# A change to a kernel

A Trainium2 kernel in Tile. Each change is traced through the code before it is run; then its result is given, and at the end why.

## The inputs

From the reference program:

~~~python
D_MODEL = 1024
BATCH = 1
SEQ = 1024
DEPTH = 2
CTX_LEN = 256
GRID_W = 64
CHUNK = 64
EPS = 1e-6
MLSTM_HEAD_DIM = 128
MLSTM_WIDTH = D_MODEL // 2
MLSTM_HEADS = MLSTM_WIDTH // MLSTM_HEAD_DIM
S5_WIDTH = D_MODEL - MLSTM_WIDTH
S5_GROUP = 16
S5_GROUPS = S5_WIDTH // S5_GROUP
S5_STATE = 64
GDN_HEAD_DIM = 128
GDN_WIDTH = D_MODEL
GDN_HEADS = GDN_WIDTH // GDN_HEAD_DIM
FFN_HIDDEN = ((8 * D_MODEL + 3 * 256 - 1) // (3 * 256)) * 256
EVEN_IN = 4 * MLSTM_WIDTH + 4 * MLSTM_HEADS + S5_WIDTH
ODD_IN = 4 * GDN_WIDTH + 4 * GDN_HEADS
kernel_name = "hybrid_mlstm_s5_gdn_prefix_dit"
~~~

The reference program's inputs, by name, type and shape:

~~~text
x: float32 [1, 1024, 1024]
c: float32 [1, 1024]
ctx: float32 [1, 256, 1024]
c_ctx: float32 [1024]
ada_w: float32 [2, 1024, 6144]
ada_b: float32 [2, 6144]
norm1_w: float32 [2, 1024]
norm2_w: float32 [2, 1024]
ffn_w1: float32 [2, 1024, 2816]
ffn_w3: float32 [2, 1024, 2816]
ffn_w2: float32 [2, 2816, 1024]
final_norm_w: float32 [1024]
ev_w_in: float32 [1, 1024, 2576]
ev_i_bias: float32 [1, 2, 4]
ev_f_bias: float32 [1, 2, 4]
ev_head_norm_w: float32 [1, 512]
ev_lam_re: float32 [1, 2, 32, 64]
ev_lam_im: float32 [1, 2, 32, 64]
ev_log_dt: float32 [1, 2, 32]
ev_b_re: float32 [1, 2, 32, 64, 16]
ev_b_im: float32 [1, 2, 32, 64, 16]
ev_c_re: float32 [1, 2, 32, 16, 64]
ev_c_im: float32 [1, 2, 32, 16, 64]
ev_d: float32 [1, 512]
ev_w_glu: float32 [1, 512, 1024]
ev_w_out: float32 [1, 1024, 1024]
od_w_in: float32 [1, 1024, 4128]
od_conv_w: float32 [1, 3, 3, 1, 3072]
od_a_log: float32 [1, 2, 8]
od_dt_bias: float32 [1, 2, 8]
od_head_norm_w: float32 [1, 1024]
od_w_out: float32 [1, 1024, 1024]
~~~

## The kernel

This version passes the check below. Parts that the changes do not touch are left out, as marked.

~~~python
from contextlib import ExitStack
import concourse.bass as bass
import concourse.tile as tile
from concourse import mybir
F32 = mybir.dt.float32
F32R = mybir.dt.float32r
BF16 = mybir.dt.bfloat16
I32 = mybir.dt.int32
AF = mybir.ActivationFunctionType
ALU = mybir.AluOpType
AX = mybir.AxisListType
PSUM = bass.MemoryType.PSUM
DRAM = bass.MemoryType.DRAM
P = 128
D = 1024
KB = D // P
NCTX = 256
NLAT = 1024
T = NCTX + NLAT
NCH = T // P
CHUNKS = [(0, 256), (256, 512), (768, 512)]
EPS = 1e-6
BIG = -1.0e30
FFN = 2816
HP = 400
Y1, Y2, Y3, Y4, Y5 = 3, 4, 3, 1, 2
N1, N2, N3, M2 = 40, 45, 68, 12
W1, W2, NI, NJ, NP, NK, NQ, NR = 1, 2, 2, 2, 4, 2, 10, 8
self_end = object()
class Kernel:
    def __init__(self, tc, ins, out, dumps=None, stop=None):
        self.tc = tc
        self.nc = tc.nc
        self.ins = ins
        self.out = out
        self.dumps = dumps or {}
        self.stop = stop
    def dump(self, name, ap):
        if name in self.dumps:
            self.nc.sync.dma_start(out=self.dumps[name], in_=ap)
    def pool(self, name, bufs=1, space=None, st=None, other=False):
        if other:
            self.tc.swap_default_side()
            try:
                return self.pool(name, bufs, space, st)
            finally:
                self.tc.swap_default_side()
        kw = {} if space is None else {"space": space}
        if space is not DRAM:
            kw["reuse_waits"] = "tile"
        return (st or self.ctx).enter_context(self.tc.tile_pool(name=name, bufs=bufs, **kw))
    def tri(self, out, fill_keep, fill_else, base, chan, step, op):
        nc = self.nc
        nc.gpsimd.memset(out, fill_keep)
        nc.gpsimd.affine_select(out=out, in_=out, pattern=[[step, out.shape[-1]]], compare_op=op,
                                fill=fill_else, base=base, channel_multiplier=chan)
    def constants(self):
        nc, c = self.nc, self.const
        self.ident = c.tile([P, P], F32, name="ident")
        self.tri(self.ident, 0.0, 1.0, 0, 1, -1, ALU.not_equal)
        self.ones = c.tile([P, P], F32, name="ones")
        nc.vector.memset(self.ones, 1.0)
    def rsqrt(self, out, v, pool, shape, iters=3):
        nc = self.nc
        t = pool.tile(shape, I32, name="rs_i")
        nc.vector.tensor_scalar(out=t, in0=v.bitcast(I32), scalar1=1, scalar2=None,
                                op0=ALU.logical_shift_right)
        nc.vector.tensor_scalar(out=out.bitcast(I32), in0=t, scalar1=-1.0, scalar2=float(0x5F3759DF),
                                op0=ALU.mult, op1=ALU.add)
        a = pool.tile(shape, F32, name="rs_a")
        for _ in range(iters):
# ... lines 72 to 78 stand in the diff
        raw = self.wraw.tile([P, KB * P], F32, name="w_raw")[:, :kb * m].rearrange("p (k n) -> p k n", n=m)
# ... lines 80 to 87 stand in the diff
    def mm3(self, ps, lhs, rhs, first, last):
        (lh, ll), (rh, rl) = lhs, rhs
        mm = self.nc.tensor.matmul
        mm(ps, lh, rh, start=first, stop=False)
        mm(ps, lh, rl, start=False, stop=False)
        mm(ps, ll, rh, start=False, stop=last)
    def dense(self, w, rhs, kb, n, c0=0, order=None, mid=0):
        ps = self.psd.tile([P, 512], F32, name="pd")
        for j, k in enumerate(order or range(kb)):
            if mid and j == kb // 2:
                self.pull(mid)
            self.mm3(ps[:, :n], (w[0][:, k, c0:c0 + P], w[1][:, k, c0:c0 + P]), rhs(k), j == 0, j == kb - 1)
        return ps[:, :n]
    def cond_vectors(self, cp):
        nc, ins = self.nc, self.ins
        rows = cp.tile([16, P], F32, name="c_rows")
        nc.sync.dma_start(out=rows[0:8], in_=ins["c"].rearrange("b (k p) -> (b k) p", p=P))
        nc.sync.dma_start(out=rows[8:16], in_=ins["c_ctx"].rearrange("(k p) -> k p", p=P))
        th = cp.tile([16, P], F32, name="c_th")
        nc.scalar.activation(out=th, in_=rows, func=AF.Tanh, scale=0.5)
        nc.vector.scalar_tensor_tensor(out=th, in0=th, scalar=1.0, in1=rows, op0=ALU.add, op1=ALU.mult)
        ps = self.psm.tile([P, 512], F32, name="c_ps", tag="pm")
        nc.tensor.transpose(ps[:, :16], th, self.ident[:16, :16])
        self.svec = self.const.tile([P, KB, 32], F32, name="svec")
        nc.vector.memset(self.svec, 0.0)
        nc.vector.tensor_scalar(out=self.svec[:, :, 0:2], in0=ps[:, :16].rearrange("p (v k) -> p k v", v=2),
                                scalar1=0.5, scalar2=None, op0=ALU.mult)
        self.mod = self.const.tile([P, 2, 48, 2], F32, name="mod")
        self.amod = self.const.tile([P, 2, 2, KB, 2], F32, name="amod")
    def cond_columns(self, cp):
        nc, ins = self.nc, self.ins
        self.adab = self.const.tile([P, 2, 48], F32, name="adab")
        for i in range(2):
            br = cp.tile([48, P], F32, name=f"b_rows{i}")
            nc.sync.dma_start(out=br, in_=ins["ada_b"][i].rearrange("(k p) -> k p", p=P))
            pb = self.psm.tile([P, 512], F32, name="b_ps", tag="pm")
            nc.tensor.transpose(pb[:, :48], br, self.ident[:48, :48])
            nc.vector.tensor_copy(self.adab[:, i], pb[:, :48])
        nr = cp.tile([64, P], F32, name="n_rows")
        nc.sync.dma_start(out=nr[0:16], in_=ins["norm1_w"].rearrange("i (k p) -> (i k) p", p=P))
        nc.sync.dma_start(out=nr[16:32], in_=ins["norm2_w"].rearrange("i (k p) -> (i k) p", p=P))
        nc.sync.dma_start(out=nr[32:36], in_=ins["ev_head_norm_w"].rearrange("i (k p) -> (i k) p", p=P))
        nc.sync.dma_start(out=nr[36:40], in_=ins["ev_d"].rearrange("i (k p) -> (i k) p", p=P))
        nc.sync.dma_start(out=nr[40:48], in_=ins["od_head_norm_w"].rearrange("i (k p) -> (i k) p", p=P))
        pn = self.psm.tile([P, 512], F32, name="n_ps", tag="pm")
        nc.tensor.transpose(pn[:, :48], nr[:48], self.ident[:48, :48])
        self.ncols = self.const.tile([P, 48], F32, name="ncols")
        nc.vector.tensor_copy(self.ncols, pn[:, :48])
        self.hnw = self.const.tile([P, 4], F32, name="hnw")
        nc.vector.tensor_scalar(out=self.hnw, in0=self.ncols[:, 32:36], scalar1=0.5, scalar2=None, op0=ALU.mult)
    def cond_steps(self, i, m):
        nc = self.nc
        w = self.ins["ada_w"][i]
        ps = self.psm.tile([P, 512], F32, name="a_ps", tag="pm")
        for k in range(KB):
            raw = self.araw.tile([P, D], F32, name="a_raw", tag="a_raw")
            self.last_load = nc.sync.dma_start(out=raw, in_=w[k * P:(k + 1) * P, m * D:(m + 1) * D]).ins
            for j in range(4):
                nc.tensor.matmul(ps[32 * j:32 * j + 32, :256], self.svec[:, k], raw[:, j * 256:(j + 1) * 256],
                                 start=(k == 0), stop=(k == KB - 1), tile_position=(0, 32 * j))
            if k < KB - 1:
                yield
        sb = self.small.tile([P, 256], F32, name="a_sb", bufs=1)
        nc.vector.tensor_copy(sb, ps[:, :256])
        pt = self.psm.tile([P, 512], F32, name="a_pt", tag="pm")
        for h in range(2):
            nc.tensor.transpose(pt[:, h * P:(h + 1) * P], sb[:, h * P:(h + 1) * P], self.ident)
        src = pt[:, :256].rearrange("p (h j r) -> p j h r", h=2, r=32)[:, :, :, 0:2]
        dst = self.mod[:, i, m * 8:(m + 1) * 8].rearrange("p (j h) v -> p j h v", h=2)
        bias = self.adab[:, i, m * 8:(m + 1) * 8].rearrange("p (j h) -> p j h", h=2).unsqueeze(3)
        nc.vector.tensor_tensor(out=dst, in0=src, in1=bias.to_broadcast([P, 4, 2, 2]), op=ALU.add)
        if m in (1, 4):
            s = m // 4
            nw = self.ncols[:, 16 * s + 8 * i:16 * s + 8 * i + 8].unsqueeze(2).to_broadcast([P, 8, 2])
            nc.vector.scalar_tensor_tensor(out=self.amod[:, i, s], in0=self.mod[:, i, m * 8:(m + 1) * 8], scalar=1.0,
                                           in1=nw, op0=ALU.add, op1=ALU.mult)
# ... lines 164 to 167 left out
    def norm_rstd(self, ssum_cols, n, scale=1.0 / D):
# ... lines 169 to 179 left out
    def norm_feed(self, key, b, x, first=0, last=KB - 1):
# ... lines 181 to 190 left out
        if b == last:
            self.sums[key].append(sq)
# ... lines 193 to 200 left out
    def acts(self, ci):
        n = CHUNKS[ci][1]
        return tuple(self.hy.tile([P, KB, n], F32R, name=f"h{p}{ci}") for p in "hl")
    def norm_part(self, i, s, ci, o, n, hs, rstd=None):
# ... lines 205 to 217 left out
        last = None
        for b in range(KB):
# ... lines 220 to 223 left out
            if last is not None:
                low(b - 1, last)
            last = tmp
            yield
        low(KB - 1, last)
    side = iter(())
    def pull(self, n=1):
        for _ in range(n):
            if next(self.side, self_end) is self_end:
                return
    def set_side(self, pieces):
        for _ in self.side:
# ... lines 236 to 253 left out
    def load_x(self, hs):
# ... lines 255 to 257 left out
        junk = hs[2][1].rearrange("p k t -> p (k t)")[:, :D]
        for ci, (t0, n) in enumerate(CHUNKS):
            xt = self.xp.tile([P, KB, n], F32, name=f"x{ci}")
            self.x.append(xt)
            src = self.ins["ctx"][0] if ci == 0 else self.ins["x"][0]
            r0 = 0 if ci == 0 else t0 - NCTX
            for j in range(n // P):
                raw = self.araw.tile([P, D], F32, name="x_raw", tag="a_raw")
                self.last_load = nc.sync.dma_start(out=raw, in_=src[r0 + j * P:r0 + (j + 1) * P, :]).ins
# ... lines 267 to 279 left out
    FWD = list(range(NCH))
    BWD = [1, 0] + list(range(NCH - 1, 1, -1))
    def even_consts(self):
        nc, c = self.nc, self.const
        self.cum = []
        for r in range(2):
# ... lines 286 to 289 left out
            self.cum.append(m)
# ... lines 291 to 293 left out
        for r in range(2):
# ... lines 295 to 300 left out
            self.maskb.append(mb)
# ... lines 302 to 327 left out
    def mlstm_gate_rows(self, hs, gp):
        nc, ins = self.nc, self.ins
# ... lines 330 to 332 left out
        hi, lo = (self.wsp.tile([P, KB * P], F32R, name=f"w_{x}").rearrange("p (k n) -> p k n", n=P) for x in ("hi", "lo"))
        for w in (hi, lo):
            nc.vector.memset(w.bitcast(F32), 0.0)
        raw4 = raw.rearrange("p k (g h) -> p k g h", h=4)
        hi4 = hi.rearrange("p k (g x) -> p k g x", x=32)[:, :, :, 0:4]
        lo4 = lo.rearrange("p k (g x) -> p k g x", x=32)[:, :, :, 0:4]
# ... lines 339 to 346 left out
        for ci, (t0, n) in enumerate(CHUNKS):
            ps = self.dense((hi, lo), lambda k: (hs[ci][0][:, k], hs[ci][1][:, k]), KB, n)
            nc.scalar.activation(out=grow[:, t0:t0 + n], in_=ps, func=AF.Identity, bias=bias)
            yield
    def mlstm_gates(self, gk):
# ... lines 352 to 405 left out
        d0 = gp.tile([64, NCH, P], F32, name="g_d0", tag="g_d0")
        nc.gpsimd.memset(d0, 0.0)
        nc.vector.tensor_copy(d0[0:32, 1:10, 0], ftr[0:32, 0:9])
        nc.vector.tensor_copy(d0[32:64, 0:1, P - 1], ftr[32:64, 1:2])
        nc.vector.tensor_copy(d0[32:64, 9:10, P - 1], ftr[32:64, 0:1])
        nc.vector.tensor_copy(d0[32:64, 2:9, P - 1], ftr[32:64, 3:10])
        d0f = d0.rearrange("p c t -> p (c t)")
# ... lines 413 to 465 left out
    def mlstm_load(self, h, t, dp, wp):
        nc = self.nc
        def load(nm, i, p):
            t[nm] = p.tile([P, T], F32, name=nm)
            return nc.sync.dma_start(out=t[nm], in_=self.p_dr[4 * h + i]).ins
        self.last_load = load("vT", 2, wp)
        with self.tc.issue_after(self.last_load):
            load("kT", 1, dp)
            load("qT", 0, dp)
            load("so", 3, dp)
    def mlstm_states(self, h, t, dp, wp):
# ... lines 477 to 480 left out
        kd = [wp.tile([P, NCH, P], F32, name=f"kd{r}") for r in range(2)]
# ... lines 482 to 506 left out
    def mlstm_weights(self, g, t, u, sp):
# ... lines 508 to 518 left out
        for r in range(2):
# ... lines 520 to 529 left out
            u["e"].append(e)
# ... lines 531 to 580 left out
    def mlstm_outputs(self, dp, wp, sp):
        ts = [{} for _ in range(4)]
        us = [{} for _ in self.GROUPS]
        states = iter(())
        self.mlstm_load(0, ts[0], dp, wp)
        yield from self.mlstm_states(0, ts[0], dp, wp)
        n = len(self.GROUPS)
        for i in range(n + 3):
            parts = []
            if 0 < i <= n:
                g = self.GROUPS[i - 1]
                parts.append((self.mlstm_heads(g, ts[g[0]], us[i - 1], sp), g[2] + 1))
            if i < n:
                g = self.GROUPS[i]
                parts.append((self.mlstm_weights(g, ts[g[0]], us[i], sp), 3))
                if i % 3 and g[0] < 3:
                    parts.append((self.take(states, 6), 6))
# ... lines 598 to 601 left out
            if i < n and i % 3 == 0 and g[0] < 4:
                h = self.GROUPS[i][0] + 1
                if h < 4:
                    self.mlstm_load(h, ts[h], dp, wp)
                    states = self.mlstm_states(h, ts[h], dp, wp)
# ... lines 607 to 611 left out
    def take(gen, n):
        for _ in range(n):
# ... lines 614 to 616 left out
    def emit(self, *streams):
        for _ in self.merge(streams):
# ... lines 619 to 626 left out
    def take(gen, n):
        for _ in range(n):
# ... lines 629 to 631 left out
    def run_pieces(self, *streams):
        with self.tc.manual_schedule(engines={mybir.EngineType.PE}):
            for _ in self.merge(streams):
                pass
    @staticmethod
    def merge(streams):
        turns = sorted(((j + 0.5) / n, i) for i, (_, n) in enumerate(streams) for j in range(n))
        for _, i in turns:
            if next(streams[i][0], self_end) is not self_end:
                yield
        for g, _ in streams:
# ... lines 643 to 646 left out
        nc, ins = self.nc, self.ins
# ... lines 648 to 762 left out
        nc, ins, k = self.nc, self.ins, self.s5k
# ... lines 764 to 874 left out
    def s5_inputs(self, hs, mp, wu):
        nc = self.nc
        w_in = self.ins["ev_w_in"][0]
        load = lambda ub: self.load_w(w_in, 0, KB, 2064 + ub * P, pool=wu if ub == 2 else None)
        self.u_dr = self.dr.tile([512, 8, self.C5], F32, name="u_dr")
        ws = [load(ub) for ub in range(3)]
        yield
        for ub, ci in [(ub, ci) for ci in range(3) for ub in range(3)] + [(3, ci) for ci in range(3)]:
            if ub == 3 and ci == 0:
                ws.append(load(3))
            t0, n = CHUNKS[ci]
            ps = self.dense(ws[ub], lambda k: (hs[ci][0][:, k], hs[ci][1][:, k]), KB, n)
# ... lines 887 to 974 left out
    def entry(self, hs, mp, keep, st):
        nc = self.nc
        norms = []
        def norm(ci):
            t0, n = CHUNKS[ci]
            rstd = self.norm_rstd(self.ssq[:, t0 // P:(t0 + n) // P], n // P)
            norms.append(self.norm_part(0, 0, ci, 0, n, hs[ci], rstd))
            emit(norms[ci], 2)
        def emit(gen, n=1000):
            for _ in self.take(gen, n):
# ... lines 985 to 1012 left out
        with self.tc.issue_after(self.last_load):
            for ci, (t0, n) in enumerate(CHUNKS):
                nc.sync.dma_start(out=self.x_dr[:, :, t0:t0 + n].rearrange("k p t -> p k t"), in_=self.x[ci])
        return u_in
    def mlstm_project(self, hs, mp):
# ... lines 1018 to 1020 left out
        for h in range(4):
            for i, (f, sc) in ((1, (AF.Copy, 128.0 ** -0.5)), (2, (AF.Copy, 1.0)), (0, (AF.Copy, 1.0)), (3, (AF.Tanh, 0.5))):
                w = self.load_w(w_in, 0, KB, i * 512 + h * P)
                for ci, (t0, n) in enumerate(CHUNKS):
# ... lines 1025 to 1029 left out
    def s5_glu(self, st):
# ... lines 1031 to 1043 left out
        for m in range(4):
            w = self.load_w(wg, 0, 4, (m * P, 512 + m * P))
# ... lines 1046 to 1053 left out
                nc.vector.scalar_tensor_tensor(out=bo[:, :, s0:s0 + ns].rearrange("p c s -> p s c"), in0=th[:, :ns * C].rearrange("p (s c) -> p s c", c=C),
                                               scalar=1.0, in1=pa.rearrange("p (s c) -> p s c", c=C), op0=ALU.add, op1=ALU.mult)
                if s0 == 6:
                    nc.sync.dma_start(out=self.ydr[4 + m], in_=bo.rearrange("p c s -> p (c s)"))
                yield
    def open_y(self, chunks):
        self.hst, self.yst = ExitStack(), ExitStack()
        self.hy = self.pool("hy", 1, st=self.hst)
        self.oq = self.pool("oq", 4, st=self.yst)
        self.ys = {ci: self.acts(ci) for ci in chunks}
    def load_y(self, k, scale):
        nc = self.nc
        t1 = T - NLAT if 0 not in self.ys else 0
        raw = self.oq.tile([P, T], F32, name="y_raw")
        nc.sync.dma_start(out=raw[:, t1:], in_=self.ydr[k, :, t1:])
        for ci, (yh, yl) in self.ys.items():
            y = raw[:, CHUNKS[ci][0]:CHUNKS[ci][0] + CHUNKS[ci][1]]
            nc.scalar.activation(out=yh[:, k], in_=y, func=AF.Copy, scale=scale)
            nc.vector.scalar_tensor_tensor(out=yl[:, k], in0=y, scalar=scale, in1=yh[:, k].bitcast(F32), op0=ALU.mult, op1=ALU.subtract)
    def out_proj(self, i, w_out, chunks, st, first, after):
        nc = self.nc
        self.yst.close()
        wr = self.pool("wr", KB // 2, st=st)
        ys = self.ys
        for ci in chunks:
            self.x[ci] = self.xp.tile([P, KB, CHUNKS[ci][1]], F32, name=f"x{ci}")
        for d in range(0, KB, 2):
            for ci in chunks:
                t0, n = CHUNKS[ci]
                nc.sync.dma_start(out=self.x[ci][:, d:d + 2], in_=self.x_dr[d:d + 2, :, t0:t0 + n].rearrange("k p t -> p k t"))
        def update(d, ci, ps):
            g = self.mod[:, i, 16 + d, (1 if ci == 0 else 0):(2 if ci == 0 else 1)]
            xd = self.x[ci][:, d]
            nc.vector.scalar_tensor_tensor(out=xd, in0=ps, scalar=g, in1=xd, op0=ALU.mult, op1=ALU.add)
            self.norm_feed((ci, 0), d, xd)
        def block(d, w, ci, mid=0):
            update(d, ci, self.dense(w, lambda k: (ys[ci][0][:, k], ys[ci][1][:, k]), KB, CHUNKS[ci][1], mid=mid))
        half = KB // 2
        with self.tc.manual_schedule(engines={mybir.EngineType.PE}):
            ws = [self.load_w(w_out, 0, KB, d * P) for d in range(2)]
            ps = {}
            for ks in (range(KB - 1), (KB - 1,)):
                for d, w in enumerate(ws):
                    for ci in chunks:
                        n = CHUNKS[ci][1]
                        if (d, ci) not in ps:
                            pool, tag = (self.psd, "pd") if len(ps) < 4 else (self.psm, "pm")
                            ps[d, ci] = pool.tile([P, 512], F32, name="po", tag=tag)[:, :n]
                        for k in ks:
                            self.mm3(ps[d, ci], (w[0][:, k], w[1][:, k]), (ys[ci][0][:, k], ys[ci][1][:, k]), k == 0, k == KB - 1)
                        if k == KB - 1:
                            update(d, ci, ps[d, ci])
            for d in range(2, half):
                w = self.load_w(w_out, 0, KB, d * P)
                for ci in chunks:
                    block(d, w, ci)
        ws = [self.load_w(w_out, 0, KB, d * P, pool=wr) for d in range(half, KB)]
        first()
        self.order.enter_context(self.in_order())
        for ci in chunks:
            for d in range(half, KB):
                block(d, ws[d - half], ci, 1 if d == half else 2)
                self.pull(1 if d == half else 2)
            self.set_side(after(ci))
    def ffn_load(self, i, m):
        return [self.load_w(self.ins[w][i], 0, KB, m * P) for w in ("ffn_w1", "ffn_w3")]
    def ffn(self, i, chunks, hs, w0, st, cond, unit, after, ready):
        nc, ins = self.nc, self.ins
        w2 = ins["ffn_w2"][i]
        G = 2 if i == 0 else 3
# ... lines 1124 to 1131 stand in the diff
            gl = gp.tile([P, nt], F32R, name="g_lo")
            for ci in chunks:
                t0, n = CHUNKS[ci][0] - T + nt, CHUNKS[ci][1]
                rhs = lambda k: (hs[ci][0][:, k], hs[ci][1][:, k])
                p1 = self.dense(w[0], rhs, KB, n, mid=mid)
                self.pull(mid)
                p3 = self.dense(w[1], rhs, KB, n, mid=4 * mid)
                self.pull(5 * mid)
                th = self.ntmp.tile([P, 512], F32, name="ntmp")
                nc.scalar.activation(out=th[:, :n], in_=p1, func=AF.Tanh, scale=0.5)
                nc.vector.scalar_tensor_tensor(out=th[:, :n], in0=th[:, :n], scalar=1.0, in1=p1, op0=ALU.add, op1=ALU.mult)
                nc.vector.tensor_tensor(out=th[:, :n], in0=th[:, :n], in1=p3, op=ALU.mult)
                nc.scalar.activation(out=gh[:, t0:t0 + n], in_=th[:, :n], func=AF.Copy, scale=0.5)
                nc.vector.scalar_tensor_tensor(out=gl[:, t0:t0 + n], in0=th[:, :n], scalar=0.5, in1=gh[:, t0:t0 + n].bitcast(F32),
                                               op0=ALU.mult, op1=ALU.subtract)
            gates[m] = (gh, gl)
        def down_block(ms, w, d, c0, ci, o, n):
            t0 = CHUNKS[ci][0] - T + nt + o
            rhs = lambda k: (gates[ms[k]][0][:, t0:t0 + n], gates[ms[k]][1][:, t0:t0 + n])
            ps = self.dense(w, rhs, len(ms), n, c0)
            g = self.mod[:, i, 40 + d, (1 if ci == 0 else 0):(2 if ci == 0 else 1)]
# ... lines 1153 to 1159 stand in the diff
                    for d in range(nw):
# ... lines 1161 to 1180 stand in the diff
        def more(m):
            up(m, self.ffn_load(i, m))
            for _ in range(4):
                next(cond, None)
        for gi, ms in enumerate(groups):
            for m in ms[1:]:
                more(m)
            if gi + 1 < len(groups):
                more(groups[gi + 1][0])
            down(ms, gi + 1 == len(groups))
    def layer0(self):
        self.x_dr = self.dr.tile([KB, P, T], F32, name="x_dr")
        self.ydr = self.dr.tile([KB, P, T], F32, name="ydr")
        so = ExitStack()
        self.even_consts()
        mg = self.pool("mg", 1, st=so)
        s5, sg = ExitStack(), ExitStack()
        with ExitStack() as s0:
            sk = ExitStack()
            self.hy = self.pool("hp", 1, st=s0)
            mp = self.pool("mp", 2, st=s0)
            gr = self.pool("mgr", 1, st=s0)
            self.s5k = self.pool("s5q", 1, st=sk)
            hs = [self.acts(ci) for ci in range(3)]
            with ExitStack() as s1:
                self.xp = self.pool("xp", 1, st=s1)
                self.araw = self.pool("araw", 3, st=s1)
                self.ntmp = self.pool("ntmp", 2, st=s1)
                order = ExitStack()
# ... lines 1210 to 1216 stand in the diff
            work = self.chain(u_in, rows, self.take(proj, NI))
            self.emit((self.take(work, W1), W1), (self.s5_inputs_outputs(), 5))
            self.emit((self.take(work, W2), W2))
            self.emit((work, 6 + NI - W1 - W2), (self.s5_in_matrices(), 16))
            self.emit((self.take(proj, NJ), NJ))
            self.emit((self.take(proj, NP), NP), (self.s5_states(*s5p), 16))
            self.emit((self.take(proj, NK), NK))
# ... lines 1224 to 1229 stand in the diff
            wp = self.pool("mh", 1, st=s0)
            dp = self.pool("mh2", 2, st=s0)
            sp = self.pool("mhs", 2, st=s0)
            heads = self.mlstm_outputs(dp, wp, sp)
            s5out = self.s5_outputs(s5)
            self.emit((self.take(heads, N1), N1))
            self.emit((self.take(heads, N2), N2), (s5out, 16))
            s5.close()
            glu = self.s5_glu(sg)
            self.emit((heads, N3), (self.take(glu, M2), M2))
        so.close()
        self.open_y((0, 1, 2))
        for h in range(4):
            self.load_y(h, self.hnw[:, h:h + 1])
        for m in range(4):
            if 3 * m + 11 > M2:
                self.emit((self.take(glu, 3), 3))
            self.load_y(4 + m, 0.5)
        sg.close()
# ... lines 1249 to 1255 stand in the diff
        self.nacc = self.pool("nacc", 3, st=xst, other=True)
        self.ntmp = self.pool("ntmp", 4, st=xst, other=True)
        self.sums = {}
        hs, hn = {}, {}
        def norm2(ci):
            hs[ci] = self.acts(ci)
            return self.norm_part(i, 1, ci, 0, CHUNKS[ci][1], hs[ci])
        w0 = []
        self.order = ExitStack()
        with ExitStack() as s0:
            self.out_proj(i, w_out, chunks, s0, lambda: w0.extend(self.ffn_load(i, 0)), norm2)
        with ExitStack() as s0:
            if cond:
                self.araw = self.pool("araw", 2, st=s0, other=True)
            self.ffn(i, chunks, hs, w0, s0, self.cond_many(cond), 512 if i == 0 else 256, lambda ci, o, n: after(ci, o, n, hn), ready)
        return hn
    def layer1_norm(self, ci, o, n, hs):
        if o == 0:
            hs[ci] = self.acts(ci)
        yield from self.norm_part(1, 0, ci, o, n, hs[ci])
        if ci > 0:
            t0 = CHUNKS[ci][0] + o
            self.nc.sync.dma_start(out=self.x_dr[:, :, t0:t0 + n].rearrange("k p t -> p k t"), in_=self.x[ci][:, :, o:o + n])
    LCH = 8
    def odd_consts(self, c):
        nc = self.nc
        self.zerob = c.tile([P, P], BF16, name="zerob")
        nc.vector.memset(self.zerob, 0.0)
        self.sel3 = c.tile([P, 20, P], BF16, name="sel3")
        with ExitStack() as s1:
            t = self.pool("oct", 1, st=s1, other=True)
            f = t.tile([P, 20, P], F32, name="sel3_f")
            nc.gpsimd.memset(f, 0.0)
            for b in range(3):
                nc.gpsimd.affine_select(out=f, in_=f, pattern=[[-1, 20], [0, P]], compare_op=ALU.not_equal,
                                        fill=1.0, base=-32 * b, channel_multiplier=1)
            nc.vector.tensor_copy(self.sel3, f)
        m = {}
        def tri(name, parts):
            f = c.tile([P, P], F32, name="m_f", bufs=2)
            nc.gpsimd.memset(f, 1.0)
            for p0, p1, up in parts:
                s = 1 if up else -1
                nc.gpsimd.affine_select(out=f[p0:p1], in_=f[p0:p1], pattern=[[s, P]], compare_op=ALU.is_ge,
                                        fill=0.0, base=-s * p0, channel_multiplier=-s)
            t = c.tile([P, P], BF16, name="m_" + name)
            nc.gpsimd.tensor_copy(t, f)
            m[name] = t
        tri("u", [(0, P, True)])
        tri("l", [(0, P, False)])
        parts = [(0, 64, True), (64, P, False)]
        tri("q64", parts)
        tri("r64", [(a, b, not u) for a, b, u in parts])
        self.om = m
    def ln32(self, out, x, pool, shape):
        nc, V = self.nc, self.nc.vector
        ei = pool.tile(shape, I32, name="ln_e")
        mi = pool.tile(shape, I32, name="ln_m")
        V.tensor_scalar(out=ei, in0=x.bitcast(I32), scalar1=23, scalar2=None, op0=ALU.logical_shift_right)
        V.tensor_scalar(out=mi, in0=x.bitcast(I32), scalar1=0x7FFFFF, scalar2=0x3F800000, op0=ALU.bitwise_and, op1=ALU.bitwise_or)
        m = mi.bitcast(F32)
        a = pool.tile(shape, F32, name="ln_a")
        s = pool.tile(shape, F32, name="ln_s")
        ef = pool.tile(shape, F32, name="ln_f")
        V.tensor_scalar(out=ef, in0=ei, scalar1=-126.5, scalar2=None, op0=ALU.add)
        r2 = 0.7071067811865476
        V.tensor_scalar(out=a, in0=m, scalar1=r2, scalar2=1.0, op0=ALU.mult, op1=ALU.add)
        V.reciprocal(out=a, in_=a)
        V.tensor_scalar(out=s, in0=m, scalar1=r2, scalar2=-1.0, op0=ALU.mult, op1=ALU.add)
# ... lines 1325 to 1333 left out
    def gdn_gates(self, hs, gk):
        nc, ins = self.nc, self.ins
        tmp = ExitStack()
        gp = self.pool("dgt", 1, st=tmp, other=True)
        w_in = ins["od_w_in"][0]
        raw = gp.tile([P, KB, 32], F32, name="dg_raw")
        nc.sync.dma_start(out=raw, in_=w_in[:, 4096:4128].rearrange("(k p) n -> p k n", p=P))
        hi = gp.tile([P, KB, P], F32R, name="dg_hi")
        lo = gp.tile([P, KB, P], F32R, name="dg_lo")
        for w in (hi, lo):
            nc.vector.memset(w.bitcast(F32), 0.0)
        raw4 = raw.rearrange("p k (g h) -> p k g h", h=8)
        hi4 = hi.rearrange("p k (g x) -> p k g x", x=32)[:, :, :, 0:8]
        lo4 = lo.rearrange("p k (g x) -> p k g x", x=32)[:, :, :, 0:8]
# ... lines 1348 to 1354 left out
        for ci, (t0, n) in enumerate(CHUNKS):
            ps = self.dense((hi, lo), lambda k: (hs[ci][0][:, k], hs[ci][1][:, k]), KB, n)
# ... lines 1357 to 1396 left out
    def conv_taps(self):
        nc = self.nc
        self.wcv = self.const.tile([P, 24, 9], F32, name="wcv")
        for q in range(3):
            rows = self.wraw.tile([P, KB * P], F32, name="w_raw")
            nc.sync.dma_start(out=rows[:9], in_=self.ins["od_conv_w"][0].rearrange("a b o n -> (a b o) n")[:, q * D:(q + 1) * D])
            pt = self.psm.tile([P, 512], F32, name="cv_pt", tag="pm")
            for b in range(KB):
                nc.tensor.transpose(pt[:, b * 9:b * 9 + 9], rows[:9, b * P:(b + 1) * P], self.ident[:9, :9])
            nc.vector.tensor_copy(self.wcv[:, q * KB:(q + 1) * KB].rearrange("p b t -> p (b t)"), pt[:, :72])
    def conv_images(self, st):
# ... lines 1408 to 1410 left out
        for i in range(2):
# ... lines 1412 to 1415 left out
            self.img.append((g, l))
        self.nimg = 0
    def conv_input(self, hs, w, img, chunks, mid=0):
        nc = self.nc
        g, l = img
        for ci in chunks:
            t0, n = CHUNKS[ci]
# ... lines 1423 to 1425 left out
            else:
                r0 = 1 + (t0 - NCTX) // 64
                nc.scalar.copy(out=g[:, r0:r0 + n // 64, 1:65], in_=ps.rearrange("p (r c) -> p r c", c=64))
            self.pull(mid)
    def conv_block(self, hs, w0, blk, out, with_ctx, pool):
# ... lines 1431 to 1433 left out
        if blk not in self.early:
            w = self.load_w(self.ins["od_w_in"][0], 0, KB, w0)
# ... lines 1436 to 1471 left out
    def gdn_gate(self, hs, h, qp):
        nc = self.nc
        w = self.load_w(self.ins["od_w_in"][0], 0, KB, 3 * D + h * P)
        for ci in (1, 2):
            t0, n = CHUNKS[ci]
# ... lines 1477 to 1482 left out
    def gdn_project(self, hs, h, tp, qp, kp):
        kT = tp.tile([P, T], F32, name="d_fT", bufs=3)
        self.conv_block(hs, D + h * P, 8 + h, kT, True, qp)
# ... lines 1486 to 1492 left out
        self.conv_block(hs, 2 * D + h * P, 16 + h, vT, True, qp)
    def gdn_keys(self, h, kqv, pool, qp):
# ... lines 1495 to 1500 left out
        for _ in range(Y1):
            yield
        with self.tc.high_priority(offset=HP):
# ... lines 1504 to 1512 left out
            G, Gt = self.gcum[:, :, :, h], self.gtot[:, :, :, h]
            ei = pool.tile([P, 2, NCH], F32, name="d_ei")
            ej = pool.tile([P, 2, NCH], F32, name="d_ej")
            nc.vector.tensor_tensor(out=ei, in0=G, in1=lkb, op=ALU.add)
            nc.vector.tensor_tensor(out=ej, in0=self.lnb[:, :, :, h], in1=G, op=ALU.subtract)
# ... lines 1518 to 1522 left out
        for _ in range(Y2):
# ... lines 1524 to 1536 left out
        for _ in range(Y3):
# ... lines 1538 to 1548 left out
        for _ in range(Y4):
            yield
        for c0, k in ((0, 2), (2, 4), (6, 4)):
            gm = []
            cs = slice(c0, c0 + k)
            for r in range(2):
# ... lines 1555 to 1561 left out
                gm.append(e)
# ... lines 1563 to 1582 left out
            for _ in range(Y5):
# ... lines 1584 to 1676 left out
    def gdn_recur(self, h, t, pool, dp, sp):
# ... lines 1678 to 1683 left out
        acc = [self.psd.tile([P, 512], F32, name="e_acc", tag="pd") for _ in range(2)]
# ... lines 1685 to 1725 left out
            if i < NCH - 1:
                yield
        o = t["o"] = pool.tile([P, self.LCH, P], F32, name="e_out")
        for a in (1, 0):
            nc.scalar.copy(out=o[:, 4 * a:4 * a + 4].rearrange("p c d -> p (c d)"), in_=acc[a])
        t["z"] = pool.tile([P, NLAT], F32, name="e_z")
        nc.sync.dma_start(out=t["z"], in_=self.z_dr[h])
        yield
    def gdn_finish(self, h, t, sp):
        nc = self.nc
        o, z = t["o"], t["z"]
        hw = self.ncols[:, 40 + h:41 + h]
        for c0 in (4, 0):
            cs = slice(c0, c0 + 4)
            sq = sp.tile([P, 4, P], F32, name="e_r1")
            nc.gpsimd.tensor_tensor(out=sq, in0=o[:, cs], in1=o[:, cs], op=ALU.mult)
            ms = sp.tile([P, 4], F32, name="e_ms")
            nc.vector.tensor_reduce(out=ms, in_=sq, axis=AX.X, op=ALU.add)
            nc.vector.scalar_tensor_tensor(out=ms, in0=ms, scalar=1.0 / P, in1=self.gF[:, h, cs], op0=ALU.mult, op1=ALU.add)
            rs = sp.tile([P, 4], F32, name="e_rs")
            self.rsqrt(rs, ms, sp, [P, 4])
            nc.gpsimd.tensor_tensor(out=o[:, cs], in0=o[:, cs], in1=rs.unsqueeze(2).to_broadcast([P, 4, P]), op=ALU.mult)
            yield
            pt = self.psd.tile([P, 512], F32, name="e_py", tag="pd")
            for c in range(4):
                nc.tensor.transpose(pt[:, c * P:(c + 1) * P], o[:, c0 + c], self.ident)
            zz = z[:, c0 * P:(c0 + 4) * P]
            nc.vector.scalar_tensor_tensor(out=zz, in0=pt, scalar=hw, in1=zz, op0=ALU.mult, op1=ALU.mult)
            yield
        nc.sync.dma_start(out=self.ydr[h, :, NCTX:], in_=z)
    def gdn_heads(self, pool, dp, sp):
        def drive(main, fill):
            while True:
                with self.tc.high_priority(offset=600):
                    if next(main, self_end) is self_end:
                        break
                for f in fill:
                    next(f, None)
            for f in fill:
                for _ in f:
                    pass
        cst = 0.25 * 128.0 ** -0.5
        self.nc.vector.tensor_scalar(out=self.gF, in0=self.gF, scalar1=EPS / cst ** 2, scalar2=None, op0=ALU.mult)
        t = self.gdn_load(0, pool, dp)
        for _ in self.gdn_inverse(0, t, dp, sp):
            pass
        last = []
        for h in range(8):
            fill = []
            if h < 7:
                tn = self.gdn_load(h + 1, pool, dp)
                fill.append(self.gdn_inverse(h + 1, tn, dp, sp))
            drive(self.gdn_recur(h, t, pool, dp, sp), last + fill)
            last = [self.gdn_finish(h, t, sp)]
            t = tn
        for _ in last[0]:
            pass
    def layer1(self):
        nc, dr = self.nc, self.dr
        self.k_dr = dr.tile([8, P, T], F32, name="k_dr")
        self.kt_dr = dr.tile([8, P, NCH, P], F32, name="kt_dr")
        self.q_dr = dr.tile([8, 2, P, NLAT], F32, name="q_dr")
        self.v_dr = dr.tile([8, P, NCH, P], F32, name="v_dr")
        self.z_dr = dr.tile([8, P, NLAT], F32, name="z_dr")
        self.ca_dr = dr.tile([8, P, NCH, P], F32, name="ca_dr")
        self.at_dr = dr.tile([8, 2, P, self.LCH, P], F32, name="at_dr")
        self.bl_dr = dr.tile([4, 8, NCH, 32, 32], F32, name="bl_dr")
        self.bo_dr = dr.tile([4, 8, NCH, 3, 32, 32], F32, name="bo_dr")
        hs = self.hs
        s1 = ExitStack()
# ... lines 1796 to 1802 stand in the diff
        self.conv_input(hs, w[0], self.img[0], (2,))
        self.conv_input(hs, w[1], self.img[1], (2,))
        self.order.close()
        self.xst.close()
        with ExitStack() as s0:
            oc = self.pool("oc", 1, st=s0, other=True)
            gk = self.pool("dg", 1, st=s0, other=True)
            with s1:
                kp = self.pool("dk", 1, st=s1)
                qp = self.pool("dq", 2, st=s1)
                tp = self.pool("dT", 1, st=s1)
                self.rows3 = []
                for i in range(2):
                    t = kp.tile([P, P], BF16, name=f"rows3_{i}")
                    nc.vector.memset(t, 0.0)
                    self.rows3.append(t)
                order = ExitStack()
                for h in range(8):
                    if h == 0:
                        self.gdn_gates(hs, gk)
                        self.odd_consts(oc)
                        bp = self.pool("db", 1, st=s0, other=True)
                        self.base_prepare(bp)
                        order.enter_context(self.tc.manual_schedule(engines={mybir.EngineType.PE}))
                    self.gdn_project(hs, h, tp, qp, kp)
                    if h in (3, 6):
                        self.gdn_base(h - 3, 3, bp)
                self.set_side(iter(()))
                self.gdn_base(6, 2, bp)
                order.close()
            self.hst.close()
            with ExitStack() as s1:
                pool = self.pool("e1", 1, st=s1)
                dp = self.pool("e2", 2, st=s1)
                sp = self.pool("e3", 2, st=s1)
                self.c0 = pool.tile([P, NCH, 3, P], F32, name="e_c0")
                self.oz = pool.tile([P, 2, NCH, P], F32, name="e_oz")
                nc.gpsimd.memset(self.c0, 0.0)
                nc.gpsimd.memset(self.oz, 0.0)
                self.gdn_heads(pool, dp, sp)
        fst = ExitStack()
        self.fin = self.pool("fin", 2, st=fst)
        self.finw = self.fin.tile([P, D], F32, name="fin_w", bufs=1)
        nc.sync.dma_start(out=self.finw, in_=self.ins["final_norm_w"].rearrange("(o n) -> o n", o=1).to_broadcast([P, D]))
        self.open_y((1, 2))
        for k in range(KB):
            self.load_y(k, 0.5)
        self.out_ffn(1, self.ins["od_w_out"][0], (1, 2), [], self.final)
        self.set_side(iter(()))
        self.order.close()
        self.xst.close()
        self.hst.close()
        fst.close()
    def final(self, ci, o, n, _):
        nc = self.nc
        xs = [self.x[ci][:, b, o:o + n] for b in range(KB)]
        rstd = self.norm_rstd(self.norm_sums((ci, o), n), n // P)
        for j in range(n // P):
            ot = self.fin.tile([P, D], F32, name="fin_o")
            for hf in range(2):
                pt = self.psm.tile([P, 512], F32, name="fin_ps", tag="pm")
                for b in range(4):
                    nc.tensor.transpose(pt[:, b * P:(b + 1) * P], xs[hf * 4 + b][:, j * P:(j + 1) * P], self.ident)
                nc.vector.scalar_tensor_tensor(out=ot[:, hf * 512:hf * 512 + 512], in0=pt, scalar=rstd[:, j:j + 1],
                                               in1=self.finw[:, hf * 512:hf * 512 + 512], op0=ALU.mult, op1=ALU.mult)
                yield
            r0 = CHUNKS[ci][0] + o - NCTX + j * P
            nc.sync.dma_start(out=self.out[0, r0:r0 + P, :], in_=ot)
    def body(self):
        self.layer0()
        self.layer1()
TC_OPTS = dict(schedule_with_timeline_sim=True)
_INS = ["x", "c", "ctx", "c_ctx", "ada_w", "ada_b", "norm1_w", "norm2_w", "ffn_w1", "ffn_w3", "ffn_w2", "final_norm_w",
        "ev_w_in", "ev_i_bias", "ev_f_bias", "ev_head_norm_w", "ev_lam_re", "ev_lam_im", "ev_log_dt", "ev_b_re", "ev_b_im",
        "ev_c_re", "ev_c_im", "ev_d", "ev_w_glu", "ev_w_out", "od_w_in", "od_conv_w", "od_a_log", "od_dt_bias",
        "od_head_norm_w", "od_w_out"]
def kernel(**inputs):
# ... lines 1880 to 1883 left out
    arrays, ins = {}, {}
    for name in _INS:
        a = np.ascontiguousarray(inputs[name])
        arrays[f"in_{name}_dram"] = a
        ins[name] = nc.dram_tensor(f"in_{name}_dram", a.shape, mybir.dt.from_np(a.dtype), kind="ExternalInput").ap()
    out = nc.dram_tensor("out_0_dram", (1, NLAT, D), F32, kind="ExternalOutput").ap()
# ... lines 1890 to 1893 left out
~~~

## The check

Each version is built for the chip and then run in the instruction-level simulator with its race detector on. The run must end, and the outputs must be finite and agree with the reference within bounds. A version can fail by a data race, a semaphore race, a deadlock, NaN or inf, wrong values, a read of memory that it has not written, or a refusal by the build. The simulator fills memory that was never written with NaN and refuses most reads of bytes that still belong to an earlier tile. Tile gives a tile its slot at its first write; tiles of one tag take their slots in the order in which the code first writes them, while other ready work may be reordered; a deadlock over slots is found when the kernel is built.

## Change 1, to the kernel above

~~~diff
--- before.py
+++ after.py
@@ -72,7 +72,7 @@
             nc.vector.tensor_tensor(out=a, in0=out, in1=out, op=ALU.mult)
             nc.vector.scalar_tensor_tensor(out=a, in0=a, scalar=-0.5, in1=v, op0=ALU.mult, op1=ALU.mult)
             nc.vector.scalar_tensor_tensor(out=out, in0=a, scalar=1.5, in1=out, op0=ALU.add, op1=ALU.mult)
-    def load_w(self, w, r0, kb, cols, n=P, pool=None):
+    def load_w(self, w, r0, kb, cols, n=P, pool=None, place=None):
         nc = self.nc
         cols = cols if isinstance(cols, tuple) else (cols,)
         m = n * len(cols)
@@ -80,8 +80,8 @@
         for j, c in enumerate(cols):
             nc.sync.dma_start(out=raw[:, :, j * n:(j + 1) * n], in_=w[r0:r0 + kb * P, c:c + n].rearrange("(k p) n -> p k n", p=P))
         pool = pool or self.wsp
-        hi = pool.tile([P, KB * P], F32R, name="w_hi")[:, :kb * m].rearrange("p (k n) -> p k n", n=m)
-        lo = pool.tile([P, KB * P], F32R, name="w_lo")[:, :kb * m].rearrange("p (k n) -> p k n", n=m)
+        place = place or [pool.tile([P, KB * P], F32R, name=f"w_{p}") for p in ("hi", "lo")]
+        hi, lo = (t[:, :kb * m].rearrange("p (k n) -> p k n", n=m) for t in place)
         nc.scalar.copy(out=hi, in_=raw)
         self.w_lo_engine.tensor_tensor(out=lo, in0=raw, in1=hi.bitcast(F32), op=ALU.subtract)
         return hi, lo
@@ -1124,8 +1124,6 @@
         nt = sum(CHUNKS[ci][1] for ci in chunks)
         gp = self.pool("fg", G + 1, st=st)
         nb = FFN // P
-        nw = 8 // G
-        wp = self.pool("fw", KB // nw - 2, st=st) if G > 2 else None
         gates = {}
         def up(m, w, mid=0):
             gh = gp.tile([P, nt], F32R, name="g_hi")
@@ -1153,7 +1151,8 @@
             xd = self.x[ci][:, d, o:o + n]
             nc.vector.scalar_tensor_tensor(out=xd, in0=ps, scalar=g, in1=xd, op0=ALU.mult, op1=ALU.add)
         def down(ms, last):
-            load = lambda d0: self.load_w(w2, ms[0] * P, len(ms), d0 * P, n=nw * P, pool=wp if last and d0 >= 2 * nw else None)
+            nw = 4 if len(ms) < 3 else 2
+            load = lambda d0, place=None: self.load_w(w2, ms[0] * P, len(ms), d0 * P, n=nw * P, place=place)
             if not last:
                 for d0 in range(0, KB, nw):
                     w = load(d0)
@@ -1161,20 +1160,22 @@
                         for ci in chunks:
                             down_block(ms, w, d0 + d, d * P, ci, 0, CHUNKS[ci][1])
                 return
-            ws = [load(d0) for d0 in range(0, KB, nw)]
+            ws = [load(d0) for d0 in range(0, KB // 2, nw)]
+            spare = [h.rearrange("p k t -> p (k t)") for h in self.acts(2)]
+            ws += [load(d0, [h[:, d0 * 512:(d0 + nw) * 512] for h in spare]) for d0 in range(KB // 2, KB, nw)]
             self.order.enter_context(self.in_order())
-            is_last = lambda ci, o, n: ci == chunks[-1] and o + n == CHUNKS[ci][1]
             for ci in chunks:
                 n = min(unit, CHUNKS[ci][1])
                 for o in range(0, CHUNKS[ci][1], n):
                     for d in range(KB):
-                        if d == nw and is_last(ci, o, n):
+                        if ci == chunks[-1] and o + n == CHUNKS[ci][1] and d in (nw, 2 * nw):
                             ready()
                         down_block(ms, ws[d // nw], d, d % nw * P, ci, o, n)
                         self.norm_feed((ci, o), d, self.x[ci][:, d, o:o + n])
                         self.pull((0, 1, 0, 1, 2, 2, 2, 2)[d])
                     self.set_side(after(ci, o, n))
-        groups = [list(range(max(m, 0), m + G)) for m in range(nb % G - G if nb % G else 0, nb, G)]
+        groups = [list(range(max(m, 0), m + G)) for m in range((nb - 3) % G - G, nb - 3, G)] + [list(range(nb - 3, nb))]
+        groups = [ms for ms in groups if ms]
         up(0, w0, 1)
         self.set_side(iter(()))
         self.order.close()
@@ -1210,7 +1211,6 @@
                 order.enter_context(self.in_pe_order())
                 u_in = self.entry(hs, mp, mg, s1)
             self.even_select(mg)
-            self.conv_taps()
             proj = self.mlstm_project(hs, mp)
             rows = self.mlstm_gate_rows(hs, gr)
             s5p = self.pool("s5s", 1, st=s5, other=True), self.pool("s5t", 2, st=s5, other=True)
@@ -1224,6 +1224,7 @@
             self.emit((self.take(proj, NQ), NQ), (self.s5_out_matrices(), 8))
             sk.close()
             self.emit((self.take(proj, NR), NR), (self.mlstm_gates(mg), 9))
+            self.conv_taps()
             self.araw = self.pool("araw", 4, st=s0)
             self.emit((proj, 48 - NI - NJ - NK - NP - NQ - NR), (self.cond_many([(0, m) for m in range(2, 5)]), 24))
         with ExitStack() as s0:
@@ -1249,7 +1250,7 @@
         order.close()
         self.early_w = []
         self.hs = self.out_ffn(0, self.ins["ev_w_out"][0], (0, 1, 2), [(0, 5)] + [(1, m) for m in range(6)], self.layer1_norm,
-                               lambda: self.early_w.append(self.load_w(self.ins["od_w_in"][0], 0, KB, D)))
+                               lambda: self.early_w.append(self.load_w(self.ins["od_w_in"][0], 0, KB, 0 if self.early_w else D)))
     def out_ffn(self, i, w_out, chunks, cond, after, ready=lambda: None):
         xst = self.xst = ExitStack()
         self.xp = self.pool("xp", 1, st=xst, other=True)
@@ -1796,7 +1797,6 @@
         self.conv_images(s1)
         self.early = (8, 0)
         w = self.early_w
-        w.append(self.load_w(self.ins["od_w_in"][0], 0, KB, 0))
         self.conv_input(hs, w[0], self.img[0], (0, 1), 1)
         self.conv_input(hs, w[1], self.img[1], (1,), 4)
         self.set_side(iter(()))
~~~

### Trace

1. The hunks in order.
 - `load_w`: a `place` list may replace the two `wsp` tiles (`w_hi`, `w_lo`, [128, 1024] F32R).
 - `ffn`: the pool `fw` and the outer `nw` are removed.
 - `down`: `nw` now comes from `len(ms)`, and `load` gains `place`.
 - Last `down`: d0 = 0, 2 go to `wsp`, and d0 = 4, 6 go into a new `self.acts(2)` (tags `hh2`, `hl2`). `ready()` is called at d = nw and d = 2*nw.
 - `groups`: a new split that always ends in [19, 20, 21].
 - `layer0`: `conv_taps` moves after `mlstm_gates` (`w_raw`, `pm`, `wcv`).
 - `ready` lambda: column D first, then column 0. `layer1`: the separate load of column 0 is removed.

2. `load_w`. The names are still `w_hi` and `w_lo`, so the tags stay the same. `raw` is filled, then `nc.scalar.copy(out=hi, in_=raw)` writes hi and the subtraction writes lo. Both targets are F32R in SBUF in either branch. A non-empty list is true, so `place or [...]` picks correctly. Closed.

3. Shapes under the new `nw`.
 - Length 1: nw = 4, m = 512, kb*m = 512.
 - Length 2: 2*512 = 1024.
 - Length 3: nw = 2, m = 256, 3*256 = 768.
 - All fit in 1024 columns. `ws[d // nw]` with nw = 2 indexes 0 to 3, and there are four entries. `d % nw * P` is 0 or 128, inside m = 256. Closed.

4. The spare slices. `self.acts(2)` gives [128, 8, 512], flattened to 4096 columns. d0 = 4 takes 2048:3072 and d0 = 6 takes 3072:4096. The first 768 columns of each are written, and only those are read. Columns 0:2048 are neither written nor read. Closed.

5. Does the new `acts(2)` tile wait for ever on its predecessor in a pool with one buffer? The older holder of `hh2`/`hl2` is the tile from `norm2`, read by `up` through `rhs = lambda k: (hs[ci][0][:, k], hs[ci][1][:, k])`. `more(21)` is traced before `down(ms, True)`, so every reader comes earlier. The next holder is created in `layer1_norm` at `if o == 0: hs[ci] = self.acts(ci)` for ci = 2. With unit 512, `self.set_side(after(ci, o, n))` for ci = 2 is reached after d = 7, the last reader of the spare. In layer 1, `final` makes no `acts`. The chain is acyclic.

6. `wsp` and `ready`. In the last down two `wsp` pairs are live, ws[0] and ws[1]. On the last chunk `ready()` at d = 2 comes after d = 0, 1, the last reads of ws[0]. At d = 4 it comes after d = 2, 3, the last reads of ws[1]. Each new pair can therefore take a released slot without waiting on later work. The argument `0 if self.early_w else D` is evaluated before the append, giving D and then 0. That matches `self.early = (8, 0)` and the order w[0], w[1]. Closed.

7. `fg` slots. Layer 0 has G + 1 = 3. In the penultimate group, 17, 18 and 19 are live; after its down, 19, 20 and 21. That is three each time. Layer 1 has four slots, and a group of three plus the next first tile needs four. Closed.

8. `conv_taps` later. It writes `wcv`, whose reader belongs to the layer 1 convolution. Its `w_raw` rows and `pm` bank are produced and consumed inside one call, and no pool is opened. Every stream in the preceding `emit` has been run by then. Closed on the printed lines.

9. Groups, by hand. Layer 0, nb = 22, G = 2: `(nb - 3) % G - G` = 1 - 2 = -1. The range -1, 1, 3, ..., 17 gives [0], [1, 2], ..., [17, 18], then [19, 20, 21]. Every m from 0 to 21 occurs once. Layer 1, G = 3: 19 % 3 - 3 = -2 gives [0], [1, 2, 3], ..., [16, 17, 18], [19, 20, 21]. Coverage is right. The old layer 0 split began with [0, 1]; the new one begins with [0].

10. What else depends on the first group? `more(m)` does `up` and then `for _ in range(4): next(cond, None)`. For layer 0 the generator is `self.cond_many(cond)`, with cond = `[(0, 5)] + [(1, m) for m in range(6)]`. The item (0, 5) writes `self.mod[:, 0, 40:48]` through `dst = self.mod[:, i, m * 8:(m + 1) * 8]`. `down_block` reads exactly those columns: `g = self.mod[:, i, 40 + d, ...]`. Is (0, 5) complete before the first `down`?

11. Steps needed. `cond_steps` loops k = 0..7 and yields when `k < KB - 1`, which is seven yields. The tail that writes `mod` runs only when the generator is resumed an eighth time. The body of `cond_many` is left out, but `self.cond_many([(0, m) for m in range(2, 5)]), 24` gives three items 24 turns, or eight turns an item. That agrees with the count.

12. Before the change. Group [0, 1]: `more(1)` makes four steps, `more(2)` makes four more, then `down([0, 1])`. The eighth step runs k = 7 and the tail, so `mod` columns 40 to 47 are written just before the first read. The count was exactly enough.

13. After the change. Group 0 is [0], so `for m in ms[1:]` is empty. `more(groups[1][0])` = `more(1)` makes four steps, k = 0 to 3. Then `down([0], False)` runs all eight d over chunks 0, 1 and 2. Its `g` is `mod[:, 0, 40 + d]`, and the tail of (0, 5) has not been traced.
 - Could another place have written it? The printed lines pass (0, 2..4) in `layer0` and (0, 5) only here. The passing version hands (0, 5) to this call.
 - `up(0, w0, 1)` and `self.pull` advance `self.side`, which holds `norm2`, not `cond`.
 - `mod` has no memset; only `svec` is cleared in `cond_vectors`.

14. Can the scheduler put the write first? The read is traced before the write, so the dependency between them is write-after-read: the tail must wait for the read. No schedule gives the read the intended value.

15. What the read returns. `mod` is a long-lived `const` tile that other items have already written into, so it owns its slot and the bytes of columns 40 to 47 are its own. Nothing has written them, so the simulator holds NaN there. `scalar_tensor_tensor(out=xd, in0=ps, scalar=g, in1=xd, op0=ALU.mult, op1=ALU.add)` multiplies by NaN and stores NaN into `self.x`, which feeds everything after.

16. Layer 1 is not affected: its cond list is empty, and 21 calls of `more` in layer 0 make 84 steps for 56 pieces.

17. Weighing. The slot chains, shapes and early weights close. The fault is certain on every schedule: layer 0's first `down` uses the gate four steps before it is made. It is a read of never-written bytes that shows as NaN, because those bytes belong to a live tile and the simulator fills them with NaN. The forecast is NaN in the residual, with a report of the unwritten read itself as the nearest alternative.

Verdict before the run: it produces NaN or inf (chance of passing: 4 in 100).

### Result

The version read memory that it had not written, or went out of bounds.

~~~text
RuntimeError: Attempt to read data for sbuf tensor mod_152 (id: 24) accessed memory that's uninitialized
~~~

## Trying a fix

Step 13 found this: `mod_152` is the `mod` tile, whose gate columns 40 to 47 the first `down` reads after four of eight steps. The repair must supply eight. Putting the short group just before the closing three restores [0, 1] first and keeps the pace of `more`.

~~~diff
--- before.py
+++ after.py
@@ -1175,6 +1175,5 @@
                         self.pull((0, 1, 0, 1, 2, 2, 2, 2)[d])
                     self.set_side(after(ci, o, n))
-        groups = [list(range(max(m, 0), m + G)) for m in range((nb - 3) % G - G, nb - 3, G)] + [list(range(nb - 3, nb))]
-        groups = [ms for ms in groups if ms]
+        groups = [list(range(m, min(m + G, nb - 3))) for m in range(0, nb - 3, G)] + [list(range(nb - 3, nb))]
         up(0, w0, 1)
         self.set_side(iter(()))
~~~

Layer 0 becomes [0, 1], ..., [16, 17], [18], [19, 20, 21]: `more(1)` and `more(2)` give eight steps before the first `down`. Layer 1 becomes [0, 1, 2], ..., [15, 16, 17], [18], [19, 20, 21]. At most three and four gate tiles are live, matching `fg`. Each m occurs once and the 84 steps remain. The remaining risk is a fault the early stop hid, in the spare tiles, the two early loads or the moved `conv_taps`. Chance of passing: 85 in 100.

The patched version passed the check.

The run confirms that the patch cures the fault: the gate columns are made before the first `down`, and no check is loosened. That `more(1)` and `more(2)` reach the tail rests on the left-out `cond_many`. The spare tiles, early loads and moved `conv_taps` passed with it, though none was tested alone, and the patched version was not run on a chip. It gives up only the leading short group; the printed code shows no second place to mend.

## Why change 1 failed

The tracing order decides, as the code fixes it: a read traced before the write of the same columns is not made to wait for it; the write waits for the read. Before the change, a full first group kept the order, with no step to spare.

A chip would be harmed too (not run): the code would scale the first group's part of the layer 0 FFN update by whatever bytes those columns held.

The trace in hindsight. The cause was right, but the forecast kind was not: NaN was forecast, and the run stopped at the uninitialized read. Steps 9 to 14 decided it.

Step 15 is false in "stores NaN into `self.x`": the simulator refused a read of `mod`, so no such store followed. Step 17 is false in "shows as NaN": it showed as the refused read, which the step had ranked only as the nearest alternative.

Steps 11 to 13 leaned on the left-out `cond_many`; its 24 turns in `layer0` agree with the count but do not prove it. The patched version changes only the split into groups and passes, which settles the slot, `fg`, spare-weight and early-weight doubts for the simulator with that split.

To carry over. When a change regroups a loop that also advances a side generator, recount the `next` calls made before the first reader of what the generator writes, here four against eight. A read of columns of a live tile that nothing has written can stop the run at the read itself, as here, before any NaN is stored.
